# A change to a kernel

A Trainium2 kernel in raw Bass. Each change is traced through the code before it is run; then its result is given, and at the end why.

## The inputs

From the reference program:

~~~python
D_MODEL = 1024
BATCH = 1
SEQ = 512
DEPTH = 1
EPS = 1e-6
GLA_HEADS = 4
GLA_DK = 48
GLA_DV = 96
GLA_GATE_RANK = 16
GLA_GATE_NORM = 16.0
GLA_CHUNK = 64
DSA_HEADS = 6
DSA_DH = 64
IDX_HEADS = 4
IDX_DIM = 32
TOPK_MAX = 256
QUERY_BLOCK = 128
POOL_GROUPS = 4
POOL_GC = 64
POOL_WINDOWS = (2, 4, 8, 16)
REL_BUCKETS = 32
REL_MAX_DIST = 128
GLA_W = GLA_HEADS * GLA_DV
DSA_W = DSA_HEADS * DSA_DH
POOL_W = POOL_GROUPS * POOL_GC
D_MIX = GLA_W + DSA_W + POOL_W
IN_SIZES = (
    GLA_HEADS * GLA_DK,
    GLA_HEADS * GLA_DK,
    GLA_W,
    GLA_GATE_RANK,
    GLA_W,
    DSA_W,
    DSA_W,
    DSA_W,
    DSA_W,
    IDX_HEADS * IDX_DIM,
    IDX_DIM,
    IDX_HEADS,
    POOL_W,
    POOL_W,
)
IN_COLS = sum(IN_SIZES)
CHUNK = 64
D_CONV = D_MODEL
CONV_WIDTH = 31
D_SGU = D_MODEL
SGU_BLOCK = 128
SGU_GROUPS = 8
SGU_GROUP_DIM = D_SGU // SGU_GROUPS
D_IN = 2 * D_CONV + 2 * D_SGU + 2 * D_MODEL
N_EXPERTS = 32
TOP_K = 4
D_EXPERT = D_MODEL
SWIGLU_LIMIT = 7.0
SSD_CONV = 5
def setup_inputs(seed=0):
    out = dict(first_inputs(seed))
    for name, value in second_inputs(seed + 1).items():
        if name != "x":
            out[name + "_2"] = value
    for name, value in third_inputs(seed + 2).items():
        if name != "x":
            out[name + "_3"] = value
    return out
def setup_inputs(seed=0):
    import zlib
    import numpy as np
    out = dict(_drawn_inputs(seed))
    spreads = {}
    factors = {'rel_bias': 3.653,
     'b_in_2': 8.0,
     'conv_b_2': 6.629,
     'ln_a_g_2': 4.221,
     'ln_a_b_2': 8.0,
     'b_a_2': 6.771,
     'ln_v_g_2': 6.066,
     'ln_v_b_2': 8.0,
     'b_s_2': 2.95,
     'b_b_2': 7.835,
     'b_out_2': 2.959,
     'b_router_2': 4.763,
     'b_gu_2': 8.0,
     'b_dn_2': 7.074,
     'norm_mlp_w_3': 7.411,
     'd_skip_3': 64.0,
     'hg_norm_w_3': 21.168,
     'dt_bias_3': 3.712,
     'a_log_3': 3.621,
     'ssd_norm_w_3': 7.639}
    for name, (base, spread) in spreads.items():
        noise = np.random.default_rng([zlib.crc32(name.encode()), seed]).standard_normal(out[name].shape)
        drawn = base * np.exp(spread * noise) if base else spread * noise
        out[name] = __import__('jax').numpy.asarray(drawn.astype(out[name].dtype))
    for name, factor in factors.items():
        out[name] = (out[name] * factor).astype(out[name].dtype)
    return out
~~~

## The kernel

This version passes the check below. Parts that the changes do not touch are left out, as marked.

~~~python
import math
from contextlib import ExitStack
import numpy as np
import concourse.bass as bass
from concourse import mybir
ACT = mybir.ActivationFunctionType
ALU = mybir.AluOpType
AX = mybir.AxisListType.X
F32 = mybir.dt.float32
U32 = mybir.dt.uint32
P = 128
T = 512
D = 1024
KT = D // P
TT = T // P
EPS = 1e-6
LN_EPS = 1e-5
GLA_H, GLA_DK, GLA_DV, GLA_RANK, GLA_CHUNK = 4, 48, 96, 16, 64
DSA_H, DSA_DH, IDX_H, IDX_DIM = 6, 64, 4, 32
# ... lines 20 to 63 left out
    at, where = 0, {}
# ... lines 65 to 77 left out
        self.nc, self.ctx, self.consts = nc, ctx, consts
        self.where, _ = constant_layout()
# ... lines 80 to 82 left out
        at, n = column_places()[0][name]
        return self.table[:, at:at + n]
    def const(self, name, rows=P):
        at, n = self.where[name]
# ... lines 87 to 97 left out
def sems(nc, ctx, *names):
    if len(USED) > 80:
        clear_used(nc, USED)
    out = [ctx.enter_context(nc.semaphore(n)) for n in names]
    assert not {s.num for s in out} & set(USED)
    ctx.callback(USED.extend, [s.num for s in out])
    return out
def bufs(nc, ctx, prefix, **shapes):
    out = []
    for name, shape in shapes.items():
        out.append(ctx.enter_context(nc.sbuf_tensor(f"{prefix}_{name}", list(shape), F32)))
    return out
# ... lines 110 to 112 left out
    def __init__(self, core, ctx, name, slots, pieces, side=None):
# ... lines 114 to 138 left out
def halves(w, order=None):
    v = w.rearrange("(k p) n -> p k n", p=P)
    order = range(v.shape[2] // D) if order is None else order
    return [(v[:, :, i * D + s * HALF:i * D + (s + 1) * HALF], 4) for i in order for s in range(2)]
# ... lines 143 to 150 left out
        self.nc, self.cond, self.ones, self.out, self.stream = nc, cond, ones, out, core.early
# ... lines 152 to 155 left out
        self.rows_copied, self.turned, self.copied, self.zeroed, self.activated = sems(
            nc, ctx, *(f"{name}_{s}" for s in ("rows_copied", "turned", "copied", "zeroed", "activated")))
# ... lines 158 to 198 left out
    at, where = 0, {}
# ... lines 200 to 211 left out
        table_loaded, table, table_copied, stored = sems(
            nc, ctx, *(f"lx_{s}" for s in ("table_loaded", "table", "table_copied", "stored")))
        loaded, vectors_zeroed, vectors_loaded, turned, copied, ones_set, columns_turned, small = sems(
            nc, ctx, *(f"lx_{s}" for s in ("loaded", "vectors_zeroed", "vectors_loaded", "turned", "copied", "ones",
                                           "columns_turned", "small")))
        block = ctx.enter_context(nc.Block())
        parts = []
        for name, (at, n) in where.items():
# ... lines 220 to 290 left out
    def __init__(self, core, ctx, name, src, dst, ones, scratch, gain, bias=None, centre=False, func=None, eps=EPS,
                 ready=None, rstd=None):
        nc = core.nc
        self.core, self.src, self.dst, self.ones, self.gain, self.bias = core, src, dst, ones, gain, bias
        self.scratch = scratch if callable(scratch) else lambda k: scratch[:, k, :]
        self.centre, self.eps, self.ready = centre, eps, ready
# ... lines 297 to 299 left out
        self.eps_col, self.warm = bufs(nc, ctx, name, eps=[P, 1], warm=[P, 1])
        if ready is not None:
            rstd = ready.rstd
        self.rstd = bufs(nc, ctx, name, rstd=[P, T])[0] if rstd is None else rstd
# ... lines 304 to 313 left out
        nc, ones = self.core.nc, self.ones
# ... lines 315 to 436 left out
    stream = core.early
    assert [len(c[2]) for c in chunks] == [p[1] for p in stream.pieces[:len(chunks)]]
    product = stream.product
# ... lines 440 to 501 left out
    gq, gk, gv, gz, gate = (to[n] for n in ("gq", "gk", "gv", "gz", "ggate"))
    with ExitStack() as ctx:
        w2, gb, ng, mask, reset, eps_col, lsig, e, kdT, S = bufs(
            nc, ctx, "gla", w2=[GLA_RANK, 192], gb=[GLA_DK, GLA_H], ng=[GLA_DV, 1], mask=[P, P],
            reset=[GLA_DK, T], eps=[P, 1], lsig=[GLA_DK, GLA_H, T],
            e=[GLA_DK, GLA_H, T], kdT=[P, GLA_H, TT, GLA_DK], S=[GLA_DK, GLA_H, CH - 1, GLA_DV])
        hidden, wh, top, mod_rows, mod_padded = bufs(nc, ctx, "sel", hidden=[P, P], wh=[P, TT, IDX_H], top=[P, 8],
                                                     mod_rows=[P, T], mod_padded=[P, KT * 32])
        z, b, kd = spare[0:GLA_DV, 0:GLA_H, :], lsig, y[0:GLA_DK]
# ... lines 511 to 517 left out
        qe, ke = gq, gk
        sq, z = z, z[0:GLA_DK]
        loaded, zeroed, pe_done, act_done, dve_done, chained = sems(
            nc, ctx, "gla_loaded", "gla_zeroed", "gla_product", "gla_scalar", "gla_vector", "gla_state")
# ... lines 522 to 736 left out
def dsa_attend(core, to, ident, ones, spare, bias, flip, windows, pick, y, cond, mod, pool_mix):
    nc = core.nc
    B = core.bank
    dq, dk, dv, gate = (to[n] for n in ("dq", "dk", "dv", "dgate"))
    units = [(t, h) for t in range(TT) for h in range(DSA_H)]
    N = len(units)
    with ExitStack() as ctx:
        L, pr, prT, peak, total = bufs(
# ... lines 745 to 860 left out
class PoolMix:
    def __init__(self, core, ctx, to, pool_w, pool_scale, y):
        nc = core.nc
        self.core, self.u, self.gate, self.y = core, to["pu"], to["pgate"], y
# ... lines 865 to 868 left out
        self.loaded, self.step, self.pooled, self.mixed, self.scaled = sems(
            nc, ctx, "pool_loaded", "pool_step", "pool_pooled", "pool_mixed", "pool_scaled")
# ... lines 871 to 876 left out
    def sums(self, dve):
# ... lines 878 to 886 left out
        src, dst = a, b
        for k, window in enumerate(WINDOWS):
# ... lines 889 to 894 left out
            src, dst = dst, src
# ... lines 896 to 907 left out
    def scale(self, dve):
        for tile in range(2):
            dve.wait_ge(self.mixed, 4)
            self.core.nc.vector.scalar_tensor_tensor(
                out=self.y[:, tile, :], in0=self.core.bank[tile][:], scalar=self.sc[:, tile:tile + 1],
                in1=self.gate[:, tile, :], op0=ALU.mult, op1=ALU.mult).then_inc(self.scaled, 1)
def mix_pieces(w_out):
    by = lambda lo, hi, p: w_out[lo:hi].rearrange("(k p) n -> p k n", p=p)
# ... lines 916 to 921 left out
        (added,) = sems(nc, ctx, "mo_added")
        block = ctx.enter_context(nc.Block())
        stream = core.early
# ... lines 925 to 967 left out
CONV_W, SGU_G = 31, 8
ALPHA = 2.0 ** 0.25
N_EXPERTS, TOP_K, D_EXPERT = 32, 4, 1024
# ... lines 971 to 974 left out
N_TABLE = (SMALL_AT + (MAX_STEPS + 2) * SMALL) // P
def linear(core, stream, name, passes, src, evict, stacked=False, more=None, background=None, normed=()):
# ... lines 977 to 1030 left out
def finish_modulation(core, name, mod, bias):
    nc = core.nc
    with ExitStack() as ctx:
        biased, done = sems(nc, ctx, f"{name}_biased", f"{name}_done")
# ... lines 1035 to 1041 left out
def mixer_in(core, hT, b_in, conv_w, conv_b, z, conv, rows_dram, normed):
    nc = core.nc
    order = (1, 0, 2, 3, 4, 5)
    funcs = {1: ACT.Sigmoid, 2: ACT.Gelu, 3: ACT.Gelu, 4: ACT.Sigmoid, 5: ACT.Sigmoid}
    PAD = CONV_W - 1
    with ExitStack() as ctx:
        (ya,) = bufs(nc, ctx, "conv", ya=[P, KT, PAD + T])
        (zeros,) = bufs(nc, ctx, "conv", zeros=[P, 256])
        padded, tap, zeroed = sems(nc, ctx, "conv_padded", "conv_tap", "conv_zeroed")
# ... lines 1051 to 1080 left out
def spatial_gating(core, u, v, w_s, b_s, ident):
    nc = core.nc
    B = core.bank
    with ExitStack() as ctx:
        ws, wsT, mask, bs, vT, mixed = bufs(nc, ctx, "sgu", ws=[P, SGU_G, P], wsT=[P, SGU_G, P], mask=[P, P],
                                            bs=[P, SGU_G, P], vT=[P, TT, D], mixed=[P, 2, T])
        loaded, w_turned, w_masked, v_turned, v_copied, product, biased, gated = sems(
# ... lines 1088 to 1139 left out
def second_mixer(core, a, xT, hT, ident, ones, mod, c):
    nc = core.nc
    with ExitStack() as ctx:
# ... lines 1143 to 1150 left out
        def gated_product(gate, bias, add_to=None):
# ... lines 1152 to 1155 left out
        with ExitStack() as s:
            n4 = Norm(core, s, "n4", conv, hT, ones, tile(0), c["ln_a_g"], c["ln_a_b"], centre=True, func=ACT.Silu,
                      eps=LN_EPS)
# ... lines 1159 to 1367 left out
def expert_blocks(core, weights, spare, ident, b_gu, unit_expert, n_steps, rows_dram):
# ... lines 1369 to 1377 left out
    with ExitStack() as ctx:
# ... lines 1379 to 1428 left out
        def _(pe):
# ... lines 1430 to 1448 left out
            def gate_up2(i, first):
# ... lines 1450 to 1452 left out
                for q in range(4):
                    pe.wait_ge(gu_loaded[0][q], 16 * i + 16)
                    for n in range(4):
# ... lines 1456 to 1458 left out
                        kk = n % 2
# ... lines 1460 to 1645 left out
def combine(core, rows_dram, row, weight, share, ident, b_dn, gain, acc, xT):
    nc = core.nc
    B = core.bank
    SLOTS = len(core.combine_gathered)
    N = TT * TOP_K
    with ExitStack() as ctx:
        rows, total, bias, shareT = bufs(nc, ctx, "combine", rows=[P, SLOTS, D], total=[P, TT, D],
                                         bias=[N_EXPERTS, D], shareT=[N_EXPERTS, T])
        gathered = core.combine_gathered
        added, used, turned, copied, loaded, share_turned, share_copied = sems(
# ... lines 1656 to 1707 left out
def experts(core, a, xT, hT, ident, ones, mod, c):
    nc = core.nc
    with ExitStack() as s:
# ... lines 1711 to 1715 left out
        rows_dram = a["y_dram"]
        with ExitStack() as w:
# ... lines 1718 to 1721 left out
            gate = bufs(nc, early, "route", wr=[P, KT, N_EXPERTS], br=[P, N_EXPERTS], number=[P, 1], upto=[P, P], part=[P, T])
# ... lines 1723 to 1736 left out
            n6 = Norm(core, early, "n6", xT, xT, ones, scratch, c["post1_g"], c["post1_b"], centre=True, eps=LN_EPS,
                      rstd=gate[-1])
# ... lines 1739 to 1746 left out
SSD_H, SSD_DH, SSD_N, SSD_G, SSD_CONV = 16, 64, 128, 2, 5
XBC = 1024 + 2 * SSD_G * SSD_N
XT = XBC // P
HG_H = 8
LB_FLOOR = 1e-30
def ssd_inputs(core, stream, hT, w_in, conv_w, conv_b, zs, xbc, dt_raw, normed):
# ... lines 1753 to 1758 left out
    with ExitStack() as ctx:
        wd, raw = bufs(nc, ctx, "si", wd=[P, KT, SSD_H], raw=[P, XT, T + 2 * PAD])
        product = stream.product
# ... lines 1762 to 1833 left out
def ssd_prepare(core, xbc, x_tm, b_tm, scores, y, skip, ident):
    nc = core.nc
    B = core.bank
    with ExitStack() as ctx:
        turned, copied, skipped = sems(nc, ctx, "sp_turned", "sp_copied", "sp_skipped")
# ... lines 1839 to 1868 left out
def ssd_direction(core, d, xbc, x_tm, b_tm, scores, dt_raw, dt_bias, a_log, y, ones, ident, rows_dram):
    nc = core.nc
    B = core.bank
    H = SSD_H
    order = list(range(TT)) if d == 0 else list(range(TT))[::-1]
    name = f"ssd{d}"
    with ExitStack() as ctx:
        (mask, reset, dt, la, G, V, I, tmp, tmp2, neg, diag, dT, GT, WT, CD, xdt, xw, gm, spread, seg, wgt, ep,
         S) = bufs(
            nc, ctx, name, mask=[P, P], reset=[H, T], dt=[H, T], la=[H, T],
            G=[H, T], V=[H, T], I=[H, T], tmp=[H, T], tmp2=[H, T], neg=[H, 1], diag=[H, TT, H], dT=[P, TT, H],
# ... lines 1880 to 1914 left out
        def _(act):
# ... lines 1916 to 1925 left out
            for k in range(KT):
                for h in (2 * k, 2 * k + 1):
                    act.wait_ge(seg_made, h + 1)
                    nc.scalar.activation(seg[:, h % 4, :], seg[:, h % 4, :], ACT.Exp,
                                         scale=1.0 if d == 0 else -1.0).then_inc(seg_exped, 1)
# ... lines 1931 to 2025 left out
        def _(pe):
            pe.wait_ge(rows_ready, 1)
            for i, rows in enumerate((dt, G, V)):
                for c in range(TT):
                    at = (i * TT + c) * H
                    nc.tensor.transpose(B[0][:, at:at + H], rows[:, c * P:(c + 1) * P], ident[0:H, 0:H])
            for c in range(TT):
                at = (3 * TT + c) * H
                mm = nc.tensor.matmul(B[0][:, at:at + H], ones[0:H, :], diag[:, c, :], start=True, stop=True)
            mm.then_inc(turned, 1)
            for i, c in enumerate(order[:-1]):
                pe.wait_ge(xw_made, i + 1)
                pe.wait_ge(state, 3 * i + 1)
                for g in range(SSD_G):
                    nc.tensor.matmul(B[1 + g][:], b_tm[:, c, g * P:(g + 1) * P], xw[:, g * 512:(g + 1) * 512],
                                     start=True, stop=True).then_inc(u_made, 1)
            pe.wait_ge(state, 3 * (TT - 1) + 1)
            pe.wait_ge(cols_ready, SSD_G + 1 + TT)
            for k in range(KT):
                if k >= 2:
                    pe.wait_ge(y_added, k - 1)
                for c in range(TT):
                    cols = slice(c * P, (c + 1) * P)
                    nc.tensor.matmul(B[4 + k % 2][:, cols], S[:, c, k * P:(k + 1) * P], xbc[:, 10 + k // 4, cols],
                                     start=True, stop=True)
                for h in (2 * k, 2 * k + 1):
                    pe.wait_ge(weights, h + 1)
                    rows = slice(SSD_DH * (h % 2), SSD_DH * (h % 2) + SSD_DH)
                    for c in range(TT):
                        cols = slice(c * P, (c + 1) * P)
# ... lines 2056 to 2077 stand in the diff
        @block.sync
        def _(sp):
            sp.dma_start(reset[:], core.const("reset128")).then_inc(loaded, 16)
            stream.load(sp, 10)
# ... lines 2082 to 2087 stand in the diff
                for s in range(2):
                    w = stream.take(pe)
                    for m in range(4):
                        n = 4 * s + m
                        if i == 0 and n == 4:
                            for k in range(KT):
# ... lines 2094 to 2105 left out
                        mm.then_inc(stream.product, 1)
        @block.scalar
        def _(act):
            func = nc.scalar.activation
            def take(i, n, into, kind):
                act.wait_ge(stream.product, base + 8 * i + n + 1)
                func(into, B[n][:], kind).then_inc(copied, 1)
            def magnitudes(d):
                for k in range(KT):
                    act.wait_ge(copied, KT * d + k + 1)
                    if d:
                        act.wait_ge(joined, k + 1)
                    func(a[:, k, :], f[d][:, k, :], ACT.Abs).then_inc(magnitude, 1)
            def rates(d):
                for k in range(KT):
                    act.wait_ge(magnitude, KT * d + k + 1)
                    func(a[:, k, :], a[:, k, :], ACT.Exp, scale=-1.0).then_inc(rate, 1)
# ... lines 2123 to 2126 left out
            def outer_magnitudes(d):
                for k in range(KT):
                    act.wait_ge(apart, KT * d + k + 1)
                    func(a[:, k, :], b[:, k, :], ACT.Abs).then_inc(outer_magnitude, 1)
            def outer_rates(d):
                for k in range(KT):
                    act.wait_ge(outer_magnitude, KT * d + k + 1)
                    func(a[:, k, :], a[:, k, :], ACT.Exp, scale=-1.0).then_inc(outer_rate, 1)
# ... lines 2135 to 2141 stand in the diff
                    func(a[:, k, :], a[:, k, :], ACT.Ln, bias=1.0).then_inc(outer_term, 1)
            steps = (magnitudes, rates, log_terms, outer_magnitudes, outer_rates, kept_parts, outer_terms)
            for k in range(KT):
                act.wait_ge(gated, k + 1)
                func(squares[:, k, :], y_ssd[:, k, :], ACT.Square).then_inc(squared, 1)
# ... lines 2147 to 2150 left out
            func(rstd[:], B[7][:], ACT.Sqrt, bias=eps_col[:], scale=1.0 / D).then_inc(std_ready, 1)
# ... lines 2152 to 2157 left out
            for n in range(8):
                if n < 7:
                    steps[n](1)
                take(VALUE, n, v_tm[:, n % 4, n // 4 * HALF:(n // 4 + 1) * HALF], ACT.Identity)
            for n in range(8):
                act.wait_ge(done, n + 1)
                take(QUERY, n, q[:, n, :], ACT.Identity)
            for n in range(8):
                act.wait_ge(joined, KT + n + 1)
                take(GATE, n, gate[:, n, :], ACT.Silu)
        @block.vector
        def _(dve):
            vec = nc.vector
            for k in range(KT):
                vec.tensor_tensor(y_ssd[:, k, :], y_ssd[:, k, :], zs[:, k, :], ALU.mult).then_inc(gated, 1)
            dve.wait_ge(std_ready, 1)
            vec.reciprocal(rstd[:], rstd[:]).then_inc(inverted, 1)
            dve.wait_ge(inverted, 1)
            dve.wait_ge(gated, KT)
            for k in range(KT):
                vec.scalar_tensor_tensor(out=y_ssd[:, k, :], in0=y_ssd[:, k, :], scalar=ssd_gain[:, k:k + 1], in1=rstd[:],
                                         op0=ALU.mult, op1=ALU.mult).then_inc(ssd_normed, 1)
            vec.tensor_tensor(diff[:], rest_log[:], floor_log[:], ALU.subtract).then_inc(diffed, 1)
            dve.wait_ge(diffed, 1)
            dve.wait_ge(loaded, 16)
            for d in range(2):
                for k in range(KT):
                    at = KT * d + k
                    dve.wait_ge(log_term, at + 1)
                    if d:
                        dve.wait_ge(totalled, k + 1)
# ... lines 2189 to 2195 stand in the diff
                    at = KT * d + k
# ... lines 2197 to 2215 stand in the diff
    LEVELS = [64, 32, 16, 8, 4, 2, 1]
# ... lines 2217 to 2232 stand in the diff
        q_half, k_half = (1, 0) if d == 0 else (0, 1)
        @block.sync
# ... lines 2235 to 2251 stand in the diff
            for h in range(HG_H):
                for i, m in enumerate(LEVELS):
                    n = h * NL + i
# ... lines 2255 to 2267 stand in the diff
            def turned_out(h):
                act.wait_ge(turned, h + 1)
# ... lines 2270 to 2301 stand in the diff
                dve.wait_ge(product, n + 1)
                dve.wait_ge(out_made, h - 1) if h >= 2 and j == 0 else None
                if n:
                    dve.wait_ge(picked, n)
                vec.copy_predicated(A[:, h % 2, :].rearrange("p (c t) -> p c t", t=P),
                                    mask[:, j, :].bitcast(U32).unsqueeze(1).to_broadcast([P, TT, P]),
                                    B[n % 4][:].rearrange("p (c t) -> p c t", t=P)).then_inc(picked, 1)
            def finish(h):
                dve.wait_ge(out_made, h + 1)
                if d == 0:
                    vec.tensor_copy(y[:, h, :], B[6 + h % 2][:]).then_inc(added, 1)
                else:
                    vec.tensor_tensor(y[:, h, :], y[:, h, :], B[6 + h % 2][:], ALU.add).then_inc(added, 1)
# ... lines 2315 to 2329 stand in the diff
                    if h or j:
                        dve.wait_ge(state, (TT - 1) * h + j)
                    if h and j == 0:
                        dve.wait_ge(out_made, h)
                    vec.scalar_tensor_tensor(out=S[:, order[j + 1], :], in0=S[:, c, :],
                                             scalar=dec[:, h, c:c + 1], in1=B[5][:, c * P:(c + 1) * P],
                                             op0=ALU.mult, op1=ALU.add).then_inc(state, 1)
            scale(0, 0)
            for h in range(HG_H):
                if h:
# ... lines 2340 to 2347 stand in the diff
                if h:
                    finish(h - 1)
                scale(h, 4)
                pick(h, 2)
                scale(h, 5)
                pick(h, 3)
                scale(h, 6)
                pick(h, 4)
                states(h)
                if h + 1 < HG_H:
                    scale(h + 1, 0)
                pick(h, 5)
            pick(HG_H - 1, NL - 1)
            pick(HG_H - 1, NL)
            finish(HG_H - 1)
        @block.tensor
        def _(pe):
            def pairs(h, j, right, left):
                n = h * NM + j
                if n >= 4:
                    pe.wait_ge(picked, n - 3)
                for c in range(TT):
                    cols = slice(c * P, (c + 1) * P)
                    mm = nc.tensor.matmul(B[n % 4][:, cols], left[:, cols], right[:, cols], start=True, stop=True)
                mm.then_inc(product, 1)
# ... lines 2373 to 2378 stand in the diff
                for c in range(TT):
                    cols = slice(c * P, (c + 1) * P)
                    nc.tensor.matmul(out[:, cols], v_tm[:, c, h * P:(h + 1) * P], A[:, h % 2, cols], start=True,
# ... lines 2382 to 2396 stand in the diff
                            cols = slice(c * P, (c + 1) * P)
                            mm = nc.tensor.transpose(B[4][:, cols], kd[:, h % 2, cols], ident[:])
                        mm.then_inc(turned, 1)
                    if i == 4:
                        pe.wait_ge(turned_copied, h + 1)
                        if h:
                            pe.wait_ge(state, (TT - 1) * h)
                        for c in range(TT):
                            cols = slice(c * P, (c + 1) * P)
# ... lines 2406 to 2412 stand in the diff
    B = core.bank
    with ExitStack() as ctx:
        (eps_col,) = bufs(nc, ctx, "hn", eps=[P, 1])
        eps_set, squared, summed, rooted, inverted, normed, done, added = sems(
            nc, ctx, *(f"hn_{s}" for s in ("eps", "squared", "summed", "rooted", "inverted", "normed", "done", "added")))
        block = ctx.enter_context(nc.Block())
# ... lines 2419 to 2423 left out
        def _(pool):
            nc.gpsimd.memset(eps_col[:], EPS).then_inc(eps_set, 1)
        @block.scalar
        def _(act):
            for k in range(HG_H):
                nc.scalar.activation(scratch[:, k, :], y[:, k, :], ACT.Square).then_inc(squared, 1)
            act.wait_ge(eps_set, 1)
            for k in range(HG_H):
                act.wait_ge(summed, k + 1)
                nc.scalar.activation(scratch[:, k, :], B[4 + k % 4][:], ACT.Sqrt, bias=eps_col[:],
                                     scale=1.0 / P).then_inc(rooted, 1)
        @block.tensor
        def _(pe):
            def sums(first):
                for k in range(first, first + 4):
# ... lines 2439 to 2441 left out
                    nc.tensor.matmul(B[4 + k % 4][:], ones[:], scratch[:, k, :], start=True, stop=True).then_inc(summed, 1)
            for i, src in enumerate((y_ssd, y_hg)):
                for s in range(2):
                    w = stream.take(pe)
                    for m in range(4):
                        n = 4 * s + m
                        if i:
                            pe.wait_ge(added, n + 1)
                        elif s:
                            pe.wait_ge(rooted, HG_H)
                        for k in range(KT):
                            if i and n == 0:
                                pe.wait_ge(done, k + 1)
                            mm = nc.tensor.matmul(B[n][:], w[:, k, m * P:(m + 1) * P], src[:, k, :], start=(k == 0),
                                                  stop=(k == KT - 1))
                        mm.then_inc(stream.product, 1)
# ... lines 2458 to 2460 left out
        def _(dve):
            def head(k):
# ... lines 2463 to 2467 left out
                nc.vector.scalar_tensor_tensor(out=y_hg[:, k, :], in0=y[:, k, :], scalar=gain[:], in1=gate[:, k, :],
                                               op0=ALU.mult, op1=ALU.mult).then_inc(done, 1)
# ... lines 2470 to 2480 left out
def lower_bounds(core, stream, raw, lower, gain1, w1, s1, gain2, w2, s2):
    nc = core.nc
    floor_log, rest_log, rest, _ = lower
# ... lines 2484 to 2515 left out
def third_columns(core, ctx):
# ... lines 2517 to 2520 left out
    more = dict(gain1=[P, KT], gain2=[P, KT], floor_log=[P, 2 * KT], rest_log=[P, 2 * KT], rest=[P, 2 * KT],
                total=[P, KT, TT], back_total=[P, KT, TT])
    c.update(zip(more, bufs(core.nc, ctx, "c3", **more)))
    return c
def store_out(core, xT, ident, out):
    nc = core.nc
    B = core.bank
    with ExitStack() as ctx:
        (rows,) = bufs(nc, ctx, "so", rows=[P, TT, D])
        turned, copied, stored = sems(nc, ctx, "so_turned", "so_copied", "so_stored")
        block = ctx.enter_context(nc.Block())
        @block.tensor
        def _(pe):
            for n in range(8):
# ... lines 2535 to 2537 left out
                mm.then_inc(turned, 1)
        @block.scalar
        def _(act):
            for n in range(8):
                act.wait_ge(turned, n + 1)
                nc.scalar.copy(rows[:, n // 2, (n % 2) * 512:(n % 2 + 1) * 512], B[n][:]).then_inc(copied, 1)
        @block.sync
        def _(sp):
            for t in range(TT):
                sp.wait_ge(copied, 2 * t + 2)
                sp.dma_start(out[0, t * P:(t + 1) * P, :], rows[:, t, :]).then_inc(stored, 16)
            sp.wait_ge(stored, 16 * TT)
def third_block(core, a, xT, hT, ident, ones, out):
    nc = core.nc
    w_in = a["w_in_3"][0]
    with ExitStack() as ctx:
        late_ctx = ctx.enter_context(ExitStack())
        hin_ctx = ctx.enter_context(ExitStack())
        si_ctx = ctx.enter_context(ExitStack())
# ... lines 2557 to 2560 left out
        lower = (c["floor_log"], c["rest_log"], c["rest"], c["total"])
        lower_bounds(core, si, c["raw_lb"], lower, c["gain1"], c["norm_mix_w"], mod[:, 8:16], c["gain2"],
                     c["norm_mlp_w"], mod[:, 32:40])
        with ExitStack() as s:
            (ycat,) = bufs(nc, s, "b3", ycat=[P, 2 * KT, T])
            y_ssd, y_hg = ycat[:, 0:KT, :], ycat[:, KT:2 * KT, :]
            with ExitStack() as r:
                zs, dt_raw = bufs(nc, r, "b3", zs=[P, KT, T], dt_raw=[SSD_H, T])
                with ExitStack() as q:
                    xbc, = bufs(nc, q, "b3", xbc=[P, XT, T])
                    with ExitStack() as n:
                        n8 = Norm(core, n, "n8", xT, xT, ones, y_hg, core.columns("post2_g_2"), core.columns("post2_b_2"),
                                  centre=True, eps=LN_EPS)
                        n9 = Norm(core, n, "n9", xT, hT, ones, y_hg, c["gain1"], mod[:, 0:8], ready=n8)
                        ssd_inputs(core, si, hT, w_in, c["conv_w"], c["conv_b"], zs, xbc, dt_raw, (n8, n9))
                    si_ctx.close()
                    b_tm, scores = bufs(nc, q, "b3", b_tm=[P, TT, SSD_G * P], scores=[P, SSD_G, T])
                    x_tm = y_hg.rearrange("p (t a) c -> p t (a c)", a=2)
                    ssd_prepare(core, xbc, x_tm, b_tm, scores, y_ssd, c["skip"], ident)
                    for d in range(2):
                        ssd_direction(core, d, xbc, x_tm, b_tm, scores, dt_raw, c["dt_bias"], c["a_log"], y_ssd,
                                      ones, ident, a["h_dram"])
                hin = Stream(core, hin_ctx, "hin", 2, halves(w_in[:, 1024 + XBC + SSD_H:], (1, 2, 3, 0, 4)), side="right")
                hq, gs = bufs(nc, r, "b3", hq=[P, KT, T], gs=[P, KT, T])
# ... lines 2585 to 2595 stand in the diff
            def add_gated(first):
                def emit(i, b, bank):
                    return nc.vector.scalar_tensor_tensor(out=xT[:, b, :], in0=bank[:],
                                                          scalar=mod[:, first + b:first + b + 1], in1=xT[:, b, :],
                                                          op0=ALU.mult, op1=ALU.add)
                return ("vector", emit)
        with ExitStack() as s:
            (up,) = bufs(nc, s, "b3", up=[P, 32, T])
            (squared,) = sems(nc, s, "up_squared")
# ... lines 2605 to 2616 left out
def build(nc, a, out):
    USED.clear()
    with ExitStack() as ctx:
        core = Core(nc, ctx, a["consts"])
        xT, hT, ident, ones = bufs(nc, ctx, "all", xT=[P, KT, T], hT=[P, KT, T], ident=[P, P], ones=[P, P])
        core.mod2, core.mod3, core.table, core.skip, core.dt_bias, core.a_log = bufs(
            nc, ctx, "all", mod2=[P, 48], mod3=[P, 48], table=[P, column_places()[1] * P], skip=[P, KT],
            dt_bias=[SSD_H, 2], a_log=[SSD_H, 2])
        early_ctx = ctx.enter_context(ExitStack())
        modulation = lambda w: [(piece, 1) for piece, _ in halves(w)]
        core.early = Stream(core, early_ctx, "early", 3, projected_pieces(a["w_in"][0])
                            + modulation(a["w_mod_2"][0]) + modulation(a["ada_w_3"][0]) + mix_pieces(a["w_out"][0])
                            + halves(a["w_in_2"][0], (1, 0, 2, 3, 4, 5)) + halves(a["w_a_2"][0])
# ... lines 2630 to 2635 stand in the diff
        second_block(core, a, xT, hT, ident, ones, early_ctx)
        third_block(core, a, xT, hT, ident, ones, out)
def kernel(**inputs):
    import numpy as _np
    import concourse.bacc as _bacc
# ... lines 2641 to 2644 left out
    for name, value in inputs.items():
        v = _np.ascontiguousarray(value)
        arrays[f"in_{name}_dram"] = v
        args[name] = nc.dram_tensor(f"in_{name}_dram", v.shape, _mybir.dt.from_np(v.dtype), kind="ExternalInput").ap()
    consts = _np.concatenate([_np.asarray(c, _np.float32) for c in constant_parts().values()], axis=1)
    arrays["consts_dram"] = _np.ascontiguousarray(consts)
    args["consts"] = nc.dram_tensor("consts_dram", consts.shape, _mybir.dt.float32, kind="ExternalInput").ap()
    args["bias_dram"] = nc.dram_tensor("bias_by_distance", (DSA_H, 5 * P), _mybir.dt.float32, kind="Internal").ap()
    args["h_dram"] = nc.dram_tensor("h_rows", (T, D), _mybir.dt.float32, kind="Internal").ap()
    args["y_dram"] = nc.dram_tensor("expert_rows", (N_TABLE * P, D), _mybir.dt.float32, kind="Internal").ap()
# ... lines 2655 to 2658 left out
~~~

## The check

Each version is built for the chip and then run in the instruction-level simulator with its race detector on. The run must end, and the outputs must be finite and agree with the reference within bounds. A version can fail by a data race, a semaphore race, a deadlock, NaN or inf, wrong values, a read of memory that it has not written, or a refusal by the build. The simulator fills memory that was never written with NaN and refuses most reads of bytes that still belong to an earlier tile.

## Change 1, to the kernel above

~~~diff
--- before.py
+++ after.py
@@ -2056,22 +2056,27 @@
                         mm = nc.tensor.matmul(B[2 + k % 2][rows, cols], xdt[:, c, h * SSD_DH:(h + 1) * SSD_DH],
                                               wgt[:, h % 4, cols], start=True, stop=True, skip_group_check=True)
                 mm.then_inc(pair_done, 1)
-def hgrn_inputs(core, stream, hT, f, q, gate, v_tm, kh, total, lower, y_ssd, zs, ssd_gain, ones):
+def kept_rows(rows_dram, d, k):
+    at = KT * P // 2 * d + P // 2 * k
+    return rows_dram[at:at + P // 2, :].rearrange("r (two t) -> (r two) t", two=2)
+def hgrn_inputs(core, stream, hT, f, q, gate, v_tm, K, total, lower, y_ssd, zs, ssd_gain, ones, kept_dram):
     nc = core.nc
     B = core.bank
-    floor_log, rest_log, rest, _ = lower
+    floor_log, rest_log, _, _ = lower
     a, b = gate, q
+    kept_stored = core.kept_stored
     with ExitStack() as ctx:
-        reset, diff, rstd, eps_col = bufs(nc, ctx, "hgate", reset=[P, T], diff=[P, 2 * KT], rstd=[P, T], eps=[P, 1])
+        reset, diff, rstd, eps_col, kept_ring = bufs(nc, ctx, "hgate", reset=[P, T], diff=[P, 2 * KT], rstd=[P, T],
+                                                     eps=[P, 1], kept=[P, 2, T])
         squares = v_tm.rearrange("p t (a c) -> p (t a) c", a=2)
         eps_set, gated, squared, square_summed, std_ready, inverted, ssd_normed = sems(
             nc, ctx, *(f"ssd_{s}" for s in ("eps_set", "gated", "squared", "square_summed", "std", "inverted", "normed")))
         (copied, loaded, diffed, magnitude, rate, log_term, kept, outer_magnitude, outer_rate, outer_term, log_sig,
-         kept_log, apart, joined, logged, summed, kept_scaled, totalled, done) = sems(
+         kept_log, apart, joined, logged, summed, totalled, shifted, done) = sems(
             nc, ctx, *(f"hgate_{s}" for s in (
                 "copied", "loaded", "diffed", "magnitude", "rate", "log_term", "kept", "outer_magnitude", "outer_rate",
-                "outer_term", "log_sig", "kept_log", "apart", "joined", "logged", "summed", "kept_scaled",
-                "totalled", "done")))
+                "outer_term", "log_sig", "kept_log", "apart", "joined", "logged", "summed", "totalled",
+                "shifted", "done")))
         block = ctx.enter_context(nc.Block())
         base = stream.base()
         FORGET, BACK, VALUE, QUERY, GATE = range(5)
@@ -2082,6 +2087,12 @@
         @block.gpsimd
         def _(pool):
             nc.gpsimd.memset(eps_col[:], EPS).then_inc(eps_set, 1)
+            for d in range(2):
+                for k in range(KT):
+                    pool.wait_ge(kept, KT * d + k + 1)
+                    pool.dma_start(kept_rows(kept_dram, d, k), kept_ring[:, k % 2, :]).then_inc(kept_stored[k % 2], 16)
+            for stored in kept_stored:
+                pool.wait_ge(stored, 16 * KT)
         @block.tensor
         def _(pe):
             for i in range(5):
@@ -2135,7 +2146,9 @@
             def kept_parts(d):
                 for k in range(KT):
                     act.wait_ge(kept_log, KT * d + k + 1)
-                    func(kh[d][:, k, :], kh[d][:, k, :], ACT.Exp).then_inc(kept, 1)
+                    if KT * d + k >= 2:
+                        act.wait_ge(kept_stored[k % 2], 16 * ((KT * d + k) // 2))
+                    func(kept_ring[:, k % 2, :], K[d][:, k, :], ACT.Exp).then_inc(kept, 1)
             def outer_terms(d):
                 for k in range(KT):
                     act.wait_ge(outer_rate, KT * d + k + 1)
@@ -2189,7 +2202,8 @@
                     vec.scalar_tensor_tensor(out=b[:, k, :], in0=f[d][:, k, :], scalar=0.0, in1=a[:, k, :], op0=ALU.min,
                                              op1=ALU.subtract).then_inc(log_sig, 1)
                     dve.wait_ge(log_sig, at + 1)
-                    vec.tensor_tensor(kh[d][:, k, :], b[:, k, :], f[d][:, k, :], ALU.subtract).then_inc(kept_log, 1)
+                    vec.scalar_tensor_tensor(out=K[d][:, k, :], in0=b[:, k, :], scalar=rest_log[:, at:at + 1],
+                                             in1=f[d][:, k, :], op0=ALU.add, op1=ALU.subtract).then_inc(kept_log, 1)
                     dve.wait_ge(kept_log, at + 1)
                     vec.tensor_scalar(b[:, k, :], b[:, k, :], diff[:, at:at + 1], None, ALU.add).then_inc(apart, 1)
                 for k in range(KT):
@@ -2197,19 +2211,21 @@
                     dve.wait_ge(outer_term, at + 1)
                     vec.scalar_tensor_tensor(out=b[:, k, :], in0=b[:, k, :], scalar=0.0, in1=a[:, k, :], op0=ALU.max,
                                              op1=ALU.add).then_inc(joined, 1)
-                    dve.wait_ge(kept, at + 1)
-                    vec.tensor_scalar(kh[d][:, k, :], kh[d][:, k, :], rest[:, at:at + 1], None, ALU.mult).then_inc(
-                        kept_scaled, 1)
                     dve.wait_ge(joined, at + 1)
                     vec.tensor_scalar(b[:, k, :], b[:, k, :], floor_log[:, at:at + 1], None, ALU.add).then_inc(logged, 1)
                     dve.wait_ge(logged, at + 1)
                     vec.tensor_tensor_scan(f[d][:, k, :], reset[:], b[:, k, :], 0.0, ALU.mult, ALU.add).then_inc(summed, 1)
                     dve.wait_ge(summed, at + 1)
                     vec.tensor_copy(total[d][:, k, :], f[d][:, k, P - 1:T:P]).then_inc(totalled, 1)
-                    if d:
-                        dve.wait_ge(totalled, at + 1)
-                        vec.tensor_tensor(f[d][:, k, :], f[d][:, k, :], b[:, k, :], ALU.subtract).then_inc(done, 1)
-def hgrn_direction(core, d, q, G, kh, total, v_tm, y, ident):
+                    dve.wait_ge(kept, at + 1)
+                    if d == 0:
+                        vec.tensor_tensor(K[d][:, k, :], f[d][:, k, :], K[d][:, k, :], ALU.subtract).then_inc(shifted, 1)
+                        continue
+                    dve.wait_ge(totalled, at + 1)
+                    vec.tensor_tensor(f[d][:, k, :], f[d][:, k, :], b[:, k, :], ALU.subtract).then_inc(done, 1)
+                    dve.wait_ge(done, k + 1)
+                    vec.tensor_tensor(K[d][:, k, :], f[d][:, k, :], K[d][:, k, :], ALU.add).then_inc(shifted, 1)
+def hgrn_direction(core, d, q, G, K, total, v_tm, y, ident, kept_dram):
     nc = core.nc
     B = core.bank
     name = f"hg{d}"
@@ -2217,16 +2233,17 @@
     NL = len(LEVELS)
     NM = NL + 1
     order = list(range(TT)) if d == 0 else list(range(TT))[::-1]
-    R = 3
+    R = 4
     with ExitStack() as ctx:
-        mask, diff, qs, ks, A, qe, kd, kdT, dec, S = bufs(
-            nc, ctx, name, mask=[P, NM, P], diff=[P, R, T], qs=[P, R, T], ks=[P, R, T], A=[P, 2, T], qe=[P, 2, T],
-            kd=[P, 2, T], kdT=[P, T], dec=[P, KT, TT], S=[P, TT, P])
-        (loaded, diffed, exped, scaled, product, picked, zeroed, decayed, end_diffed, end_exped, end_scaled, turned,
-         turned_copied, u_made, state, out_made, added) = sems(
+        mask, qs, ks, A, qe, kd, kdT, kept, dec, S = bufs(
+            nc, ctx, name, mask=[P, NM, P], qs=[P, R, T], ks=[P, R, T], A=[P, 2, T], qe=[P, 2, T],
+            kd=[P, 2, T], kdT=[P, T], kept=[P, 2, T], dec=[P, KT, TT], S=[P, TT, P])
+        (loaded, diffed, q_exped, k_exped, scaled, product, picked, zeroed, started, decayed, end_diffed, end_exped, end_scaled, turned,
+         turned_copied, u_made, state, out_made, added, *kept_loaded) = sems(
             nc, ctx, *(f"{name}_{s}" for s in (
-                "loaded", "diffed", "exped", "scaled", "product", "picked", "zeroed", "decayed", "end_diffed",
-                "end_exped", "end_scaled", "turned", "turned_copied", "u_made", "state", "out_made", "added")))
+                "loaded", "diffed", "q_exped", "k_exped", "scaled", "product", "picked", "zeroed", "started", "decayed", "end_diffed",
+                "end_exped", "end_scaled", "turned", "turned_copied", "u_made", "state", "out_made", "added",
+                "kept_loaded0", "kept_loaded1")))
         block = ctx.enter_context(nc.Block())
         def halves(ap, m):
             return ap.rearrange("p (b two m) -> p b two m", two=2, m=m)
@@ -2235,17 +2252,20 @@
         def _(sp):
             sp.dma_start(mask[:].rearrange("p l t -> p (l t)"),
                          core.const("levels" if d == 0 else "levels_back")).then_inc(loaded, 16)
+            for h in range(HG_H):
+                if h >= 2:
+                    sp.wait_ge(product, NM * (h - 1))
+                sp.dma_start(kept[:, h % 2, :], kept_rows(kept_dram, d, h)).then_inc(kept_loaded[h % 2], 16)
         @block.gpsimd
         def _(pool):
             nc.gpsimd.memset(qs[:], 0.0).then_inc(zeroed, 1)
             nc.gpsimd.memset(ks[:], 0.0).then_inc(zeroed, 1)
-            nc.gpsimd.memset(A[:], 0.0).then_inc(zeroed, 1)
-            nc.gpsimd.memset(S[:, order[0], :], 0.0).then_inc(zeroed, 1)
+            pool.wait_ge(zeroed, 2)
             def end_diff(h):
-                g = G[:, h, :].rearrange("p (c t) -> p c t", t=P)
-                e = (kd if d == 0 else qe)[:, h % 2, :].rearrange("p (c t) -> p c t", t=P)
+                source, e = (K, kd) if d == 0 else (G, qe)
+                g = source[:, h, :].rearrange("p (c t) -> p c t", t=P)
+                e = e[:, h % 2, :].rearrange("p (c t) -> p c t", t=P)
                 if h >= 2:
-                    pool.wait_ge(end_scaled, h - 1)
                     pool.wait_ge(out_made, h - 1)
                 nc.gpsimd.tensor_tensor(e, total[:, h, :].unsqueeze(2).to_broadcast([P, TT, P]), g,
                                         ALU.subtract).then_inc(end_diffed, 1)
@@ -2255,13 +2275,14 @@
                     if i == 2:
                         end_diff(h)
                     if n >= R:
-                        pool.wait_ge(exped, n - R + 1)
-                    src = halves(G[:, h, :], m)
-                    edge = src[:, :, 0, m - 1:m] if d == 0 else src[:, :, 1, 0:1]
-                    nb = T // (2 * m)
-                    flat = G[:, h, :].rearrange("p (b m) -> p b m", m=2 * m)
-                    nc.gpsimd.tensor_tensor(diff[:, n % R, :].rearrange("p (b m) -> p b m", m=2 * m), flat,
-                                            edge.to_broadcast([P, nb, 2 * m]), ALU.subtract).then_inc(diffed, 1)
+                        before, level = divmod(n - R, NL)
+                        pool.wait_ge(product, before * NM + level + 1)
+                    g, shifted = halves(G[:, h, :], m), halves(K[:, h, :], m)
+                    qd, kk = halves(qs[:, n % R, :], m), halves(ks[:, n % R, :], m)
+                    edge = (g[:, :, 0, m - 1:m] if d == 0 else g[:, :, 1, 0:1]).to_broadcast([P, T // (2 * m), m])
+                    nc.gpsimd.tensor_tensor(qd[:, :, q_half, :], g[:, :, q_half, :], edge, ALU.subtract)
+                    nc.gpsimd.tensor_tensor(kk[:, :, k_half, :], shifted[:, :, k_half, :], edge,
+                                            ALU.subtract).then_inc(diffed, 1)
         @block.scalar
         def _(act):
             nc.scalar.activation(dec[:], total[:], ACT.Exp).then_inc(decayed, 1)
@@ -2270,32 +2291,29 @@
                 nc.scalar.copy(kdT[:], B[4][:]).then_inc(turned_copied, 1)
             def ends(h):
                 act.wait_ge(end_diffed, h + 1)
-                one, other = (kd, qe) if d == 0 else (qe, kd)
+                one, other, source = (kd, qe, G) if d == 0 else (qe, kd, K)
                 nc.scalar.activation(one[:, h % 2, :], one[:, h % 2, :], ACT.Exp)
-                nc.scalar.activation(other[:, h % 2, :], G[:, h, :], ACT.Exp).then_inc(end_exped, 1)
+                nc.scalar.activation(other[:, h % 2, :], source[:, h, :], ACT.Exp).then_inc(end_exped, 1)
             for h in range(HG_H):
                 for i, m in enumerate(LEVELS):
                     n = h * NL + i
                     if i == 2:
                         ends(h)
                     act.wait_ge(diffed, n + 1)
-                    if n < R:
-                        act.wait_ge(zeroed, 2)
-                    else:
-                        act.wait_ge(product, h * NM + i - R + (0 if i >= R else 0) + 1 if i >= R else
-                                    (h - 1) * NM + NL + i - R + 1)
-                    src, qd, kk = (halves(x[:, n % R, :], m) for x in (diff, qs, ks))
-                    nc.scalar.activation(qd[:, :, q_half, :], src[:, :, q_half, :], ACT.Exp,
-                                         scale=1.0 if d == 0 else -1.0)
-                    nc.scalar.activation(kk[:, :, k_half, :], src[:, :, k_half, :], ACT.Exp,
-                                         scale=-1.0 if d == 0 else 1.0).then_inc(exped, 1)
+                    qd, kk = (halves(x[:, n % R, :], m) for x in (qs, ks))
+                    nc.scalar.activation(qd[:, :, q_half, :], qd[:, :, q_half, :], ACT.Exp,
+                                         scale=1.0 if d == 0 else -1.0).then_inc(q_exped, 1)
+                    nc.scalar.activation(kk[:, :, k_half, :], kk[:, :, k_half, :], ACT.Exp,
+                                         scale=-1.0 if d == 0 else 1.0).then_inc(k_exped, 1)
                     if i == 4:
                         turned_out(h)
         @block.vector
         def _(dve):
             vec = nc.vector
+            vec.memset(A[:], 0.0).then_inc(started, 1)
+            vec.memset(S[:, order[0], :], 0.0).then_inc(started, 1)
             dve.wait_ge(loaded, 16)
-            dve.wait_ge(zeroed, 4)
+            dve.wait_ge(started, 2)
             dve.wait_ge(decayed, 1)
             def pick(h, j):
                 n = h * NM + j
@@ -2315,15 +2333,12 @@
             def scale(h, i):
                 m = LEVELS[i]
                 n = h * NL + i
-                dve.wait_ge(exped, n + 1)
-                qd, qq, kk, kq = (halves(x, m) for x in (qs[:, n % R, :], q[:, h, :], ks[:, n % R, :], kh[:, h, :]))
-                vec.tensor_tensor(qd[:, :, q_half, :], qd[:, :, q_half, :], qq[:, :, q_half, :], ALU.mult)
-                vec.tensor_tensor(kk[:, :, k_half, :], kk[:, :, k_half, :], kq[:, :, k_half, :],
-                                  ALU.mult).then_inc(scaled, 1)
+                dve.wait_ge(q_exped, n + 1)
+                qd, qq = halves(qs[:, n % R, :], m)[:, :, q_half, :], halves(q[:, h, :], m)[:, :, q_half, :]
+                vec.tensor_tensor(qd, qd, qq, ALU.mult).then_inc(scaled, 1)
             def scale_ends(h):
                 dve.wait_ge(end_exped, h + 1)
-                vec.tensor_tensor(qe[:, h % 2, :], qe[:, h % 2, :], q[:, h, :], ALU.mult)
-                vec.tensor_tensor(kd[:, h % 2, :], kd[:, h % 2, :], kh[:, h, :], ALU.mult).then_inc(end_scaled, 1)
+                vec.tensor_tensor(qe[:, h % 2, :], qe[:, h % 2, :], q[:, h, :], ALU.mult).then_inc(end_scaled, 1)
             def states(h):
                 for j, c in enumerate(order[:-1]):
                     dve.wait_ge(u_made, h + 1)
@@ -2340,8 +2355,8 @@
                     pick(h - 1, NL - 1)
                     pick(h - 1, NL)
                 scale(h, 1)
+                scale(h, 2)
                 scale_ends(h)
-                scale(h, 2)
                 pick(h, 0)
                 scale(h, 3)
                 pick(h, 1)
@@ -2373,6 +2388,7 @@
             def output(h):
                 pe.wait_ge(picked, NM * (h + 1))
                 pe.wait_ge(state, (TT - 1) * (h + 1))
+                pe.wait_ge(end_scaled, h + 1)
                 if h >= 2:
                     pe.wait_ge(added, h - 1)
                 out = B[6 + h % 2]
@@ -2382,15 +2398,17 @@
                                      stop=False)
                     mm = nc.tensor.matmul(out[:, cols], S[:, c, :], qe[:, h % 2, cols], start=False, stop=True)
                 mm.then_inc(out_made, 1)
+            pe.wait_ge(zeroed, 2)
             for h in range(HG_H):
                 for i in range(NL):
                     n = h * NL + i
+                    pe.wait_ge(k_exped, n + 1)
                     pe.wait_ge(scaled, n + 1)
                     pairs(h, i, qs[:, n % R, :], ks[:, n % R, :])
                     if i == 1 and h:
                         output(h - 1)
                     if i == 2:
-                        pe.wait_ge(end_scaled, h + 1)
+                        pe.wait_ge(end_exped, h + 1)
                         if h:
                             pe.wait_ge(turned_copied, h)
                         for c in range(TT):
@@ -2406,7 +2424,8 @@
                             mm = nc.tensor.matmul(B[5][:, cols], kdT[:, cols], v_tm[:, c, h * P:(h + 1) * P],
                                                   start=True, stop=True)
                         mm.then_inc(u_made, 1)
-                pairs(h, NL, q[:, h, :], kh[:, h, :])
+                pe.wait_ge(kept_loaded[h % 2], 16 * (h // 2 + 1))
+                pairs(h, NL, q[:, h, :], kept[:, h % 2, :])
             output(HG_H - 1)
 def mixed_out(core, stream, y, y_ssd, y_hg, gain, gate, ones, scratch, xT, scale):
     nc = core.nc
@@ -2585,11 +2604,12 @@
                 with ExitStack() as q:
                     ff, fb, kf = bufs(nc, q, "b3", ff=[P, KT, T], fb=[P, KT, T], kf=[P, KT, T])
                     v_tm = y_hg.rearrange("p (t a) c -> p t (a c)", a=2)
-                    f, kh, total = (ff, fb), (kf, zs), (c["total"], c["back_total"])
-                    hgrn_inputs(core, hin, hT, f, hq, gs, v_tm, kh, total, lower, y_ssd, zs, c["ssd_norm_w"], ones)
+                    f, K, total = (ff, fb), (kf, zs), (c["total"], c["back_total"])
+                    hgrn_inputs(core, hin, hT, f, hq, gs, v_tm, K, total, lower, y_ssd, zs, c["ssd_norm_w"], ones,
+                                a["y_dram"])
                     hin_ctx.close()
                     for d in range(2):
-                        hgrn_direction(core, d, hq, f[d], kh[d], total[d], v_tm, hT, ident)
+                        hgrn_direction(core, d, hq, f[d], K[d], total[d], v_tm, hT, ident, a["y_dram"])
                 late = Stream(core, late_ctx, "late", 3, stacked_halves(a["w_out_3"][0]) + halves(a["w_up_3"][0])
                               + stacked_halves(a["w_down_3"][0]), side="right")
                 mixed_out(core, late, hT, y_ssd, y_hg, c["hg_norm_w"], gs, ones, hq, xT, mod[:, 16:24])
@@ -2630,6 +2650,7 @@
                             + halves(a["w_b_2"][0]) + halves(a["w_out_2"][0]), side="right")
         core.rows_placed, core.rows_zeroed, core.bias_windows = (
             ctx.enter_context(nc.semaphore(n)) for n in ("rows_placed", "rows_zeroed", "bias_windows"))
+        core.kept_stored = [ctx.enter_context(nc.semaphore(f"kept_stored{s}")) for s in range(2)]
         core.combine_gathered = [ctx.enter_context(nc.semaphore(f"combine_gathered{s}")) for s in range(4)]
         load_x(core, a, xT, ident, ones)
         first_block(core, a, xT, hT, ident, ones)
~~~

### Trace

1. Hunks in order.
- `kept_rows` maps 64 rows of a DRAM table to a [128, 512] view. `hgrn_inputs` takes `K` and `kept_dram`, adds the 2-slot `kept_ring`, and swaps `kept_scaled` for `shifted`.
- The Pool block gains 16 DMA stores. ACT writes exp into the ring. DVE folds `rest_log` into `K`, then makes `K = f - K` (d=0) or `f + K` (d=1).
- `hgrn_direction`: R goes 3 to 4, `diff` goes, `kept` comes. `exped` splits in two, and `started` and two `kept_loaded` are added.
- SP loads `kept`. Pool subtracts directly into halves of `qs`/`ks`. ACT exponentiates in place. DVE scales only q.
- DVE takes over the `A` and `S` memsets. `scale(h, 2)` moves before `scale_ends(h)`. PE gets new waits.
- Callers pass `y_dram`; `core.kept_stored` holds two semaphores.

2. DRAM view. `KT * P // 2 * d` is 512·d, and k adds 64·k. The last slice is rows 960 to 1023. Rows have 1024 floats, so `(r two)` has uniform step 512 and the view is 128 by 512. The table has `N_TABLE * P` rows; its constants are left out, but it holds expert rows for 512 tokens × 4 choices, more than 1024. Both directions use disjoint rows.

3. Ring. With at = 8d+k, ACT waits `kept_stored[k % 2] >= 16 * (at // 2)` from at=2. At at=2 slot 0 has had one store: 16. At at=9 slot 1 has had stores 1,3,5,7: 64 = 16·4. At at=15: 112, seven stores. Pool waits `kept >= at+1` before each store. Each slot's next store follows an ACT write that waited for the previous store, so one DMA per semaphore is in flight. The final `16 * KT` = 128 is eight stores per slot. The Trainium skill's DMA page asks for the full count before dependent work; that is kept. `kept_stored` is outside `USED`, so the clearing of used numbers does not touch it.

4. Could DVE and ACT lock in `hgrn_inputs`? In the second loop DVE waits `outer_term`, then `kept`. ACT runs `kept_parts` before `outer_terms`, and `kept_parts` needs only the first DVE loop and Pool. No cycle. Is `K` overwritten while ACT reads it? `dve.wait_ge(kept, at + 1)` precedes both new writes. For d=1, `done >= k+1` is right, because `done` rises only in d=1. ACT then writes QUERY into q, which is b, after `done`; the new `K` op does not read b, so that stays safe.

5. Arithmetic. K first holds log sigmoid(-f) + rest_log, so its exp is the old scaled `kh`, provided `rest` is exp of `rest_log`. Its making is left out, but `diff` uses `rest_log` in the same role. For d=0, K = G - log k; ACT with scale -1 on K - edge gives k·exp(edge - G). For d=1, K = G + log k, scale 1, gives k·exp(G - edge). Ends: d=0 kd = exp(total - K); d=1 kd = exp(K). Both match the removed products, and the exponents stay nonpositive up to rounding.

6. Slots hold levels of different m. n=0 (m=64) and n=4 (m=4) share slot 0, so positions outside the new half keep old scaled values. Does that spoil a product? Each matmul output element depends on one q column and one k column, and `copy_predicated` takes the masked positions only. The stale values are finite. With R=3 the reuse mixed levels equally, and the mask is what makes it harmless. At first use, `pool.wait_ge(zeroed, 2)` and PE's `zeroed >= 2` cover the memsets.

7. Slot reuse. Pool for n waits product `before*8 + level + 1`. At n=4: divmod(0,7) gives product 1. At n=7: (0,3), product 4. At n=55: divmod(51,7) = (7,2), product 59. That is the pair that read the slot. ACT's in-place write follows through `diffed`, DVE's through `q_exped`. PE waits `k_exped` and `scaled`, so both operands are complete. Pool's q subtraction carries no increment, the k subtraction does; each Q7 core reaches the second only after its share of the first, and completion needs all eight.

8. Ends. Pool dropped `end_scaled` and keeps `out_made >= h-1`. Output(h-2) follows PE's new `end_scaled` wait and the kd transposes of head h-2, so kd and qe are both free. ACT's `other` write is ordered through `end_diffed`. PE transposes kd after `end_exped`; qe is read in `output` after `end_scaled`.

9. Deadlock, middle head h. DVE `scale(h, 2)` now precedes `scale_ends`. It needs ACT past `ends(h)`, Pool past `end_diff(h)` with output(h-2), and product (h-1,5). PE issued all of these before, or they need only picks already made. `scale(h, 4)` needs product (h,0), which needs no pick of head h. `scale(h+1, 0)` needs product (h,3); its pick requirement is met. `pick(h-1, 7)` needs PE's `kept_loaded` and picks through (h-1,3), already done. At h=0 `end_diff` waits on nothing; the last head ends with picks 6 and 7, then output(7). No cycle.

10. `kept` loads. For h>=2 SP waits `product >= 8(h-1)`, which includes head h-2's last pair, the reader of that slot. PE waits 16, 16, 32, ... up to 64 per slot semaphore. All loads are waited for. The reads follow Pool's final store waits and the block boundary.

11. `A` and `S`: DVE waits `started >= 2` before picks. PE reads S only after `state >= 3(h+1)`, raised by DVE after that wait. The name tuple has 19 plus 2 entries against 19 names and a starred two. In `hgrn_inputs` the removed and added names balance at 19.

12. Operands. Pool's level subtractions are 3-D SBUF patterns [P, T/2m, m] with the partition from dim 0; no PSUM. At m=1 the edge slice is 0:1. The `rest_log` scalar is a [P,1] column.

13. Space in `hgrn_inputs`, bytes: xT/hT 32768, ident/ones 1024, small globals 432, ycat 32768, zs 16384, dt_raw 2048, hq/gs 32768, ff/fb/kf 49152, hin two slots of 16384, `hgate` 8260, c3 extras 512: 208884. The limit is about 212992. That leaves about 4,000 for the column table and other unseen columns; the table's count is left out, and a table of 768 floats takes 3072. This fits narrowly but is not proved. In `hgrn_direction` the net is +2048 with hin's 32768 released.

14. Weighing. No race, lock or numeric fault is found. The riskiest new access is Pool writing `qs`/`ks` while PE may still read them, closed by `pool.wait_ge(product, before * NM + level + 1)`. The residual risk is the SBUF total of step 13. The forecast is a pass.

Verdict before the run: it passes the check (chance of passing: 81 in 100).

### Result

The version passed the check. It also gave the right result on a Trainium2 chip.

## Why change 1 passed

A near version failed with a semaphore race:

~~~text
SemaphoreRace: Activation (I-9133) waits for semaphore $107 kept_stored >= 16, which can be met by Pool (I-8587) (incremented it to 16) and also by Pool (I-8589) (incremented it to 32): on hardware the wait may pass after either.
~~~

From that version to this one (the hunks that bear on the fault; 2 others are left out):

~~~diff
--- before.py
+++ after.py
@@ -2091,6 +2091,7 @@
                 for k in range(KT):
                     pool.wait_ge(kept, KT * d + k + 1)
-                    pool.dma_start(kept_rows(kept_dram, d, k), kept_ring[:, k % 2, :]).then_inc(kept_stored, 16)
-            pool.wait_ge(kept_stored, 16 * 2 * KT)
+                    pool.dma_start(kept_rows(kept_dram, d, k), kept_ring[:, k % 2, :]).then_inc(kept_stored[k % 2], 16)
+            for stored in kept_stored:
+                pool.wait_ge(stored, 16 * KT)
         @block.tensor
         def _(pe):
@@ -2147,5 +2148,5 @@
                     act.wait_ge(kept_log, KT * d + k + 1)
                     if KT * d + k >= 2:
-                        act.wait_ge(kept_stored, 16 * (KT * d + k - 1))
+                        act.wait_ge(kept_stored[k % 2], 16 * ((KT * d + k) // 2))
                     func(kept_ring[:, k % 2, :], K[d][:, k, :], ACT.Exp).then_inc(kept, 1)
             def outer_terms(d):
@@ -2648,6 +2649,7 @@
                             + halves(a["w_in_2"][0], (1, 0, 2, 3, 4, 5)) + halves(a["w_a_2"][0])
                             + halves(a["w_b_2"][0]) + halves(a["w_out_2"][0]), side="right")
-        core.rows_placed, core.rows_zeroed, core.bias_windows, core.kept_stored = (
-            ctx.enter_context(nc.semaphore(n)) for n in ("rows_placed", "rows_zeroed", "bias_windows", "kept_stored"))
+        core.rows_placed, core.rows_zeroed, core.bias_windows = (
+            ctx.enter_context(nc.semaphore(n)) for n in ("rows_placed", "rows_zeroed", "bias_windows"))
+        core.kept_stored = [ctx.enter_context(nc.semaphore(f"kept_stored{s}")) for s in range(2)]
         core.combine_gathered = [ctx.enter_context(nc.semaphore(f"combine_gathered{s}")) for s in range(4)]
         load_x(core, a, xT, ident, ones)
~~~

The riskiest place is the two-slot `kept_ring`. ACT overwrites a slot that a Pool DMA may still be reading. Stores to both slots can be in flight at once, because Pool waits only for `kept` between them.

The wait that keeps it right is `act.wait_ge(kept_stored[k % 2], 16 * ((KT * d + k) // 2))`. Before write 2 it asks slot 0's semaphore for 16, and only store 0 can have raised that. Store 2 cannot start until write 2 has raised `kept`. Before write 15 it asks slot 1 for 112, which is seven stores.

The near version had one semaphore and `16 * (KT * d + k - 1)`. At write 2 that is 16 while stores 0 and 1 are both outstanding. The message says so: Activation's wait for `kept_stored >= 16` can be met by I-8587 or by I-8589. That these are stores 0 and 1 is likely; the message gives only their counts.

The message gives the checker's rule. The Trainium skill's DMA page gives the chip's reason: DMAs need not finish in issue order, and two in flight on one semaphore can fill a count with partial completions. Stale or overwritten `kept` rows from the near version on a chip: not run.

For the memsets, `started` counts DVE's and `zeroed` counts Pool's, so `pool.wait_ge(zeroed, 2)` has one source.

The trace in hindsight. The forecast was right. Step 3 decided it: it counted 16, 64 and 112 per slot and found one store in flight per semaphore, which is exactly what the near version lacked. Steps 7 and 10 close the reuse of `qs`/`ks` and of `kept`.

Step 11 checked `started >= 2` but did not ask why it is separate from `zeroed`; with a shared semaphore, DVE's memsets could meet Pool's wait.

Step 2 rested on left-out constants for the table size, step 5 on the unseen making of `rest`, and step 13 on unseen columns. Its 208884 bytes and about 4,000 left over recount correctly. The pass settles that the space fits, that the rows are in bounds and that the values agree. Step 14 named a different access as riskiest, though step 3 had closed the ring.

To carry over. When a change adds a ring drained by DMAs, count how many DMAs can be outstanding on each semaphore at every wait. If a second slot's store that a wait does not count can be in flight, and its increment is ordered after neither that wait nor the increments the wait counts, give each slot its own semaphore and recount the thresholds per slot.
